# Priming the accumulator-full and modulation-full semaphores, and shifting the ScalarE and VectorE waits on them

A Trainium2 kernel in raw Bass, reviewed for correctness before it was run.

## The reference

~~~python
import math
import jax, jax.numpy as jnp
from jax import lax
import numpy as np
D_MODEL = 1024
BATCH = 1
SEQ = 512
DEPTH = 2
GRID_W = 64
CTX_LEN = 256
HEAD_DIM = 64
GQA_Q_HEADS = 8
GQA_KV_HEADS = 2
GQA_GROUP = GQA_Q_HEADS // GQA_KV_HEADS
DIFF_HEADS = 4
DIFF_V_DIM = 2 * HEAD_DIM
CONV_CH = 512
CONV_WIDTH = 31
D_FF = -(-8 * D_MODEL // (3 * 256)) * 256
Q_BLOCK = 128
ROPE_THETA = 10000.0
EPS = 1e-6
ATTN_SCALE = HEAD_DIM ** -0.5
GQA_Q_W = GQA_Q_HEADS * HEAD_DIM
GQA_KV_W = GQA_KV_HEADS * HEAD_DIM
DIFF_QK_W = DIFF_HEADS * 2 * HEAD_DIM
DIFF_V_W = DIFF_HEADS * DIFF_V_DIM
CONV_IN_W = 2 * CONV_CH
IN_WIDTHS = (GQA_Q_W, GQA_KV_W, GQA_KV_W, DIFF_QK_W, DIFF_QK_W, DIFF_V_W, CONV_IN_W)
D_IN = sum(IN_WIDTHS)
IN_OFFSETS = tuple(int(v) for v in np.cumsum(IN_WIDTHS)[:-1])
N_BRANCH = 3
kernel_name = "hybrid_gqa_diffattn_conformer_prefix_dit"
def rms_norm(x, g):
    xf = x.astype(jnp.float32)
    y = xf * lax.rsqrt(jnp.mean(xf * xf, axis=-1, keepdims=True) + EPS)
    return (y * g.astype(jnp.float32)).astype(x.dtype)
def layer_norm(x, g, b):
    xf = x.astype(jnp.float32)
    mu = jnp.mean(xf, axis=-1, keepdims=True)
    xc = xf - mu
    var = jnp.mean(xc * xc, axis=-1, keepdims=True)
    y = xc * lax.rsqrt(var + EPS) * g.astype(jnp.float32) + b.astype(jnp.float32)
    return y.astype(x.dtype)
def modulate(h, shift, scale):
    return h * (1 + scale) + shift
def axial_rope_tables(n_tokens):
    rows = n_tokens // GRID_W
    row = jnp.repeat(jnp.arange(rows, dtype=jnp.float32), GRID_W)
    col = jnp.tile(jnp.arange(GRID_W, dtype=jnp.float32), rows)
    n_freq = HEAD_DIM // 4
    inv = ROPE_THETA ** (-jnp.arange(n_freq, dtype=jnp.float32) / n_freq)
    ang = jnp.stack([row[:, None] * inv, col[:, None] * inv], axis=1)
    return jnp.cos(ang), jnp.sin(ang)
def apply_axial_rope(x, cos, sin):
    n_freq = HEAD_DIM // 4
    mid = (1,) * (x.ndim - 3)
    cb = cos.reshape((cos.shape[0],) + mid + (2, n_freq))
    sb = sin.reshape((sin.shape[0],) + mid + (2, n_freq))
    xf = x.astype(jnp.float32).reshape(x.shape[:-1] + (2, 2, n_freq))
    x1 = xf[..., 0, :]
    x2 = xf[..., 1, :]
    out = jnp.stack([x1 * cb - x2 * sb, x2 * cb + x1 * sb], axis=-2)
    return out.reshape(x.shape).astype(x.dtype)
def project_heads(p, g_q_gqa, g_k_gqa, g_q_diff, g_k_diff, rope):
    B, T, _ = p.shape
    gq, gk, gv, dq, dk, dv, cu = jnp.split(p, IN_OFFSETS, axis=-1)
    gq = rms_norm(gq.reshape(B, T, GQA_KV_HEADS, GQA_GROUP, HEAD_DIM), g_q_gqa)
    gk = rms_norm(gk.reshape(B, T, GQA_KV_HEADS, HEAD_DIM), g_k_gqa)
    gv = gv.reshape(B, T, GQA_KV_HEADS, HEAD_DIM)
    dq = rms_norm(dq.reshape(B, T, DIFF_HEADS, 2, HEAD_DIM), g_q_diff)
    dk = rms_norm(dk.reshape(B, T, DIFF_HEADS, 2, HEAD_DIM), g_k_diff)
    dv = dv.reshape(B, T, DIFF_HEADS, DIFF_V_DIM)
    if rope is not None:
        cos, sin = rope
        gq = apply_axial_rope(gq, cos, sin)
        gk = apply_axial_rope(gk, cos, sin)
        dq = apply_axial_rope(dq, cos, sin)
        dk = apply_axial_rope(dk, cos, sin)
    return gq, gk, gv, dq, dk, dv, cu
def gqa_attend(q, k, v):
    s = jnp.einsum('bqkgd,btkd->bkgqt', q * ATTN_SCALE, k).astype(jnp.float32)
    p = jax.nn.softmax(s, axis=-1).astype(v.dtype)
    return jnp.einsum('bkgqt,btkd->bqkgd', p, v)
def diff_attend(q, k, v, lam):
    s = jnp.einsum('bqhmd,bthmd->bhmqt', q * ATTN_SCALE, k).astype(jnp.float32)
    p = jax.nn.softmax(s, axis=-1)
    w = (p[:, :, 0] - lam * p[:, :, 1]).astype(v.dtype)
    return jnp.einsum('bhqt,bthe->bqhe', w, v)
def blocked_queries(fn, q):
    B, T = q.shape[:2]
    nb = T // Q_BLOCK
    qb = jnp.moveaxis(q.reshape((B, nb, Q_BLOCK) + q.shape[2:]), 1, 0)
    ob = lax.map(fn, qb)
    return jnp.moveaxis(ob, 0, 1).reshape((B, T) + ob.shape[3:])
def depthwise_conv(u, w, b):
    out = lax.conv_general_dilated(
        u, w[:, None, :].astype(u.dtype), window_strides=(1,),
        padding=[(CONV_WIDTH // 2, CONV_WIDTH // 2)],
        dimension_numbers=('NWC', 'WIO', 'NWC'),
        feature_group_count=u.shape[-1])
    return out + b
def conformer_conv(cu, w_dw, b_dw, g_ln, b_ln, w_c):
    a, g = jnp.split(cu, 2, axis=-1)
    u = a * jax.nn.sigmoid(g)
    u = depthwise_conv(u, w_dw, b_dw)
    u = jax.nn.silu(layer_norm(u, g_ln, b_ln))
    return u @ w_c
def merge_branches(h, o_gqa, o_diff, cu, lam_init, g_subln, w_a, w_b, w_dw, b_dw, g_ln, b_ln, w_c,
                   w_gate, b_gate, w_out):
    B, T, _ = h.shape
    y_a = o_gqa.reshape(B, T, GQA_Q_W) @ w_a
    o_diff = rms_norm(o_diff, g_subln) * (1.0 - lam_init)
    y_b = o_diff.reshape(B, T, DIFF_V_W) @ w_b
    y_c = conformer_conv(cu, w_dw, b_dw, g_ln, b_ln, w_c)
    gates = jax.nn.sigmoid(h @ w_gate + b_gate)
    g_a, g_b, g_c = jnp.split(gates, N_BRANCH, axis=-1)
    return (g_a * y_a + g_b * y_b + g_c * y_c) @ w_out
def swiglu(h, w_in, w_out):
    g, u = jnp.split(h @ w_in, 2, axis=-1)
    return (jax.nn.silu(g) * u) @ w_out
def setup_inputs(seed: int = 0) -> dict:
    key = jax.random.key(seed)
    ks = jax.random.split(key, 32)
    f32 = jnp.float32
    nrm = lambda k, shape, s: jax.random.normal(k, shape, f32) * s
    gain = lambda k, shape: 1.0 + 0.02 * jax.random.normal(k, shape, f32)
    L = DEPTH
    return {
        "x": nrm(ks[0], (BATCH, SEQ, D_MODEL), 1.0),
        "c": nrm(ks[1], (BATCH, D_MODEL), 1.0),
        "ctx": nrm(ks[2], (BATCH, CTX_LEN, D_MODEL), 1.0),
        "c_ctx": nrm(ks[3], (D_MODEL,), 1.0),
        "w_mod": nrm(ks[4], (L, D_MODEL, 6 * D_MODEL), 0.5 * D_MODEL ** -0.5),
        "b_mod": nrm(ks[5], (L, 6 * D_MODEL), 0.02),
        "g_norm1": gain(ks[6], (L, D_MODEL)),
        "w_in": nrm(ks[7], (L, D_MODEL, D_IN), D_MODEL ** -0.5),
        "w_gate": nrm(ks[8], (L, D_MODEL, N_BRANCH * D_MODEL), D_MODEL ** -0.5),
        "b_gate": nrm(ks[9], (L, N_BRANCH * D_MODEL), 0.02),
        "g_q_gqa": gain(ks[10], (L, HEAD_DIM)),
        "g_k_gqa": gain(ks[11], (L, HEAD_DIM)),
        "g_q_diff": gain(ks[12], (L, HEAD_DIM)),
        "g_k_diff": gain(ks[13], (L, HEAD_DIM)),
        "lambda_q1": nrm(ks[14], (L, HEAD_DIM), 0.1),
        "lambda_k1": nrm(ks[15], (L, HEAD_DIM), 0.1),
        "lambda_q2": nrm(ks[16], (L, HEAD_DIM), 0.1),
        "lambda_k2": nrm(ks[17], (L, HEAD_DIM), 0.1),
        "g_subln": gain(ks[18], (L, DIFF_V_DIM)),
        "w_dw": nrm(ks[19], (L, CONV_WIDTH, CONV_CH), CONV_WIDTH ** -0.5),
        "b_dw": nrm(ks[20], (L, CONV_CH), 0.02),
        "g_conv_ln": gain(ks[21], (L, CONV_CH)),
        "b_conv_ln": nrm(ks[22], (L, CONV_CH), 0.02),
        "w_a": nrm(ks[23], (L, GQA_Q_W, D_MODEL), GQA_Q_W ** -0.5),
        "w_b": nrm(ks[24], (L, DIFF_V_W, D_MODEL), DIFF_V_W ** -0.5),
        "w_c": nrm(ks[25], (L, CONV_CH, D_MODEL), CONV_CH ** -0.5),
        "w_out": nrm(ks[26], (L, D_MODEL, D_MODEL), D_MODEL ** -0.5),
        "g_norm2": gain(ks[27], (L, D_MODEL)),
        "w_ffn_in": nrm(ks[28], (L, D_MODEL, 2 * D_FF), D_MODEL ** -0.5),
        "w_ffn_out": nrm(ks[29], (L, D_FF, D_MODEL), D_FF ** -0.5),
    }
def reference(x, c, ctx, c_ctx, w_mod, b_mod, g_norm1, w_in, w_gate, b_gate,
              g_q_gqa, g_k_gqa, g_q_diff, g_k_diff,
              lambda_q1, lambda_k1, lambda_q2, lambda_k2, g_subln,
              w_dw, b_dw, g_conv_ln, b_conv_ln, w_a, w_b, w_c, w_out,
              g_norm2, w_ffn_in, w_ffn_out):
    n_lat = x.shape[1]
    rope = axial_rope_tables(n_lat)
    xc = ctx
    for l in range(DEPTH):
        last = l == DEPTH - 1
        lam_init = 0.8 - 0.6 * math.exp(-0.3 * l)
        lam = (jnp.exp(jnp.sum(lambda_q1[l].astype(jnp.float32) * lambda_k1[l].astype(jnp.float32)))
               - jnp.exp(jnp.sum(lambda_q2[l].astype(jnp.float32) * lambda_k2[l].astype(jnp.float32)))
               + lam_init)
        mod = jax.nn.silu(c) @ w_mod[l] + b_mod[l]
        sh1, sc1, gt1, sh2, sc2, gt2 = jnp.split(mod[:, None, :], 6, axis=-1)
        mod_c = jax.nn.silu(c_ctx) @ w_mod[l] + b_mod[l]
        csh1, csc1, cgt1, csh2, csc2, cgt2 = jnp.split(mod_c, 6, axis=-1)
        qk_gains = (g_q_gqa[l], g_k_gqa[l], g_q_diff[l], g_k_diff[l])
        branch_w = (g_subln[l], w_a[l], w_b[l], w_dw[l], b_dw[l], g_conv_ln[l], b_conv_ln[l], w_c[l],
                    w_gate[l], b_gate[l], w_out[l])
        h = modulate(rms_norm(x, g_norm1[l]), sh1, sc1)
        hc = modulate(rms_norm(xc, g_norm1[l]), csh1, csc1)
        gq, gk, gv, dq, dk, dv, cu = project_heads(h @ w_in[l], *qk_gains, rope)
        gqc, gkc, gvc, dqc, dkc, dvc, cuc = project_heads(hc @ w_in[l], *qk_gains, None)
        gk_all = jnp.concatenate([gkc, gk], axis=1)
        gv_all = jnp.concatenate([gvc, gv], axis=1)
        dk_all = jnp.concatenate([dkc, dk], axis=1)
        dv_all = jnp.concatenate([dvc, dv], axis=1)
        o_gqa = blocked_queries(lambda qb: gqa_attend(qb, gk_all, gv_all), gq)
        o_diff = blocked_queries(lambda qb: diff_attend(qb, dk_all, dv_all, lam), dq)
        y = merge_branches(h, o_gqa, o_diff, cu, lam_init, *branch_w)
        if not last:
            oc_gqa = gqa_attend(gqc, gkc, gvc)
            oc_diff = diff_attend(dqc, dkc, dvc, lam)
            yc = merge_branches(hc, oc_gqa, oc_diff, cuc, lam_init, *branch_w)
        x = x + gt1 * y
        if not last:
            xc = xc + cgt1 * yc
        x = x + gt2 * swiglu(modulate(rms_norm(x, g_norm2[l]), sh2, sc2), w_ffn_in[l], w_ffn_out[l])
        if not last:
            xc = xc + cgt2 * swiglu(modulate(rms_norm(xc, g_norm2[l]), csh2, csc2),
                                    w_ffn_in[l], w_ffn_out[l])
    return x
_drawn_inputs = setup_inputs
def setup_inputs(seed=0):
    import zlib
    import numpy as np
    out = dict(_drawn_inputs(seed))
    spreads = {}
    factors = {'g_norm1': 8.0,
     'b_gate': 8.0,
     'g_q_gqa': 8.0,
     'g_k_gqa': 8.0,
     'g_q_diff': 8.0,
     'g_k_diff': 8.0,
     'lambda_q1': 3.426,
     'lambda_k1': 4.061,
     'lambda_q2': 3.51,
     'lambda_k2': 4.711,
     'g_subln': 8.0,
     'b_dw': 8.0,
     'g_conv_ln': 8.0,
     'b_conv_ln': 8.0,
     'g_norm2': 6.657}
    for name, (base, spread) in spreads.items():
        noise = np.random.default_rng([zlib.crc32(name.encode()), seed]).standard_normal(out[name].shape)
        drawn = base * np.exp(spread * noise) if base else spread * noise
        out[name] = __import__('jax').numpy.asarray(drawn.astype(out[name].dtype))
    for name, factor in factors.items():
        out[name] = (out[name] * factor).astype(out[name].dtype)
    return out
~~~

## The kernel before

This version passed the check below.

Parts that the change does not touch are left out, as marked.

~~~python
from contextlib import ExitStack, contextmanager
import math
import numpy as np
import concourse.bass as bass
from concourse import mybir
F32 = mybir.dt.float32
F32R = mybir.dt.float32r
ALU = mybir.AluOpType
ACT = mybir.ActivationFunctionType
AX_X = mybir.AxisListType.X
P = 128
D = 1024
KC = D // P
DEPTH = 2
LAT, CTX = 512, 256
TOK = LAT + CTX
HEAD = 64
GRID_W = 64
THETA = 10000.0
EPS = 1e-6
CONV_CH, TAPS = 512, 31
CC = CONV_CH // P
PAD = TAPS // 2
TAPS4 = 8
UW = PAD + LAT + PAD + CTX + PAD + 1
D_FF = 2816
FC = D_FF // P
IN_TILES = 26
GROUPS = [(0, 8), (8, 8), (16, 6)]
MOD_GROUP = 256
MOD_GROUPS = 6 * D // MOD_GROUP
MOD_FIRST = 2 * D // MOD_GROUP
SH1, SC1, GT1, SH2, SC2, GT2 = range(6)
V_C = 0
V_BMOD = V_C + KC * 2
V_G = V_BMOD + DEPTH * 6 * KC * 2
V_BGATE = V_G + DEPTH * 2 * KC * 2
V_GQK = V_BGATE + DEPTH * 24
V_GSUB = V_GQK + DEPTH * 4
V_BDW = V_GSUB + DEPTH
V_GLN = V_BDW + DEPTH * CC
V_BLN = V_GLN + DEPTH * CC
V_LAM = V_BLN + DEPTH * CC
VECS = V_LAM + DEPTH * 4 * HEAD
K_COS, K_SIN, K_ONES, K_BLOCK, K_ID = 0, LAT, 2 * LAT, 2 * LAT + P, 2 * LAT + 2 * P
CONSTS = 2 * LAT + 3 * P
# ... lines 47 to 80 left out
def build(nc, xT, vecs, consts, wdw, w_mod, w_in, w_gate, w_br, w_out, w_fi, w_fo, out):
    x_next = nc.dram_tensor("x_next", (P, KC, LAT), F32).ap()
    with ExitStack() as ctx:
        def sb(name, shape, dt):
            return ctx.enter_context(nc.sbuf_tensor(name, shape, dt))
        sems = {}
        def S(name):
            if name not in sems:
                sems[name] = ctx.enter_context(nc.semaphore("s_" + name))
            return sems[name]
        H = sb("H", [P, 2, KC, TOK], F32R)
        RB = sb("RB", [P, 2 * KC * TOK], F32R)
        WHI = sb("WHI", [P, 2, KC * P], F32R)
        WLO = sb("WLO", [P, 2, KC * P], F32R)
        STG = sb("STG", [P, 2, KC * P], F32)
        X = sb("X", [P, KC, TOK], F32)
        M = sb("M", [P, KC * TOK + 768], F32)
        U = sb("U", [P, CC * UW], F32)
        G = sb("G", [P, TOK], F32)
        T = sb("T", [P, TOK], F32)
        R = sb("R", [P, TOK], F32)
        V = sb("V", [P, VECS], F32)
        K = sb("K", [P, CONSTS], F32)
        WDW = sb("WDW", [P, DEPTH, CC, 4 * TAPS4], F32)
        MOD = sb("MOD", [P, DEPTH, 6, KC, 2], F32)
        A = sb("A", [P, DEPTH, 2, KC, 2], F32)
        SCX = sb("SCX", [P, KC, P], F32R)
        NEGLAM = sb("NEGLAM", [P, DEPTH], F32)
        GS = sb("GS", [P, DEPTH], F32)
        EC = sb("EC", [P, 4], F32)
        NM = sb("NM", [P, 4], F32)
        L = sb("L", [P, 4], F32)
        RL = sb("RL", [P, 4], F32)
        RLN = sb("RLN", [P, 2], F32)
        v4 = lambda t, o, a, b: t[:, o:o + a * b].rearrange("p (a b) -> p a b", b=b)
        cat = lambda t, k, n=TOK: v4(t, k * n, 1, n)[:, 0, :]
        QK = RB[:, 0:4 * TOK].rearrange("p (w s t) -> p w s t", w=2, s=2)
        VT = RB[:, 4 * TOK:6 * TOK].rearrange("p (s k d) -> p s k d", s=2, k=6)
        PT = RB[:, 6 * TOK:6 * TOK + 4 * 1536].rearrange("p (b s k q) -> p b s k q", b=2, s=2, k=6)
        BR = RB[:, :].rearrange("p (s k t) -> p s k t", s=2, k=KC)
        MOD1 = MOD[:, :, :, :, :].rearrange("p l a k s -> p (l a k s)")
        MM = M[:, 0:KC * TOK].rearrange("p (k t) -> p k t", k=KC)
        PR = M[:, 0:4 * TOK].rearrange("p (n t) -> p n t", n=4)
        XG = M[:, 4 * TOK:6 * TOK].rearrange("p (n t) -> p n t", n=2)
        XS = M[:, 6 * TOK:8 * TOK].rearrange("p (n t) -> p n t", n=2)
        OSQ = M[:, 8 * TOK:9 * TOK].rearrange("p (n q) -> p n q", n=3)
        MROW = M[0:4, 8 * TOK:8 * TOK + MOD_GROUP]
        SC = v4(R, 0, KC, 2)
        LM = R[:, 16:32]
        COS, SIN = K[:, K_COS:K_COS + LAT], K[:, K_SIN:K_SIN + LAT]
        ONES, BLOCK, IDENT = (K[:, o:o + P] for o in (K_ONES, K_BLOCK, K_ID))
        ps = lambda n, w: ctx.enter_context(nc.psum_tensor(n, [P, w], F32))
# ... lines 133 to 159 left out
        def mod_here(l, b=None, g=None):
            return l == 0 and (b is not None or g < 2)
        def with_mod(per, here):
            return dict(per, tile=per["tile"] + 2, mod=1) if here else per
# ... lines 164 to 181 left out
        XW = UW - TAPS
# ... lines 183 to 189 left out
        def _(sp):
# ... lines 191 to 206 left out
            for l in range(DEPTH):
# ... lines 208 to 240 left out
                if l == 0:
                    sp.dma_start(x_next, X[:, :, 0:LAT]).then_inc(S("saved"), 16)
                    sp.wait_ge(S("saved"), 16)
                    sp.sem_inc(S("x_saved"), 1)
                else:
                    sp.dma_start(out, X[:, :, 0:LAT]).then_inc(S("stored"), 16)
                    sp.wait_ge(S("stored"), 16)
        @block.gpsimd
        def _(pool):
            c = Counts()
            def split(n):
# ... lines 252 to 255 left out
                c.step("tile")
            pool.sem_inc(S("w_split"), 2)
            nc.gpsimd.memset(U[:, :], 0.0).then_inc(S("u_zero"), 1)
            nc.gpsimd.memset(EC[:, 0:1], EPS).then_inc(S("ec"), 1)
# ... lines 260 to 297 left out
        def _(pe):
# ... lines 299 to 303 left out
            def close_acc(mm):
                mm.then_inc(S("acc_full"), 1)
                c.step("acc")
            def open_aux():
# ... lines 308 to 331 left out
            def mod_group():
                pe.wait_ge(S("mod_row"), c.at("mod") + 1)
                for q in range(2):
                    s, _ = c.pair("tile")
                    pe.wait_ge(S("w_split"), c.at("tile") + 3)
                    for k in range(4):
                        for w in (WHI, WLO):
                            mm = nc.tensor.matmul(sco[0][:, 0:MOD_GROUP], SCX[:, 4 * q + k, :],
                                                  w[:, s, k * MOD_GROUP:(k + 1) * MOD_GROUP],
                                                  start=(q == k == 0 and w is WHI), stop=(q == 1 and k == 3 and w is WLO))
                    mm.then_inc(S("mod_full"), 1)
                    c.step("tile")
                c.step("mod")
            def turn_mod():
                pe.wait_ge(S("mod_row"), c.at("mod") + 1)
                pe.wait_ge(S("mod_sum"), c.at("mod"))
                pe.sem_inc(S("pe_turn"), 1)
                for k in range(2):
                    t = nc.tensor.transpose(sco[1][:, 4 * k:4 * k + 4], MROW[:, k * P:(k + 1) * P], IDENT[0:4, 0:4])
# ... lines 351 to 406 left out
            for l in range(DEPTH):
                norm(l, 0, TOK)
                wide, slim = ranges(l, True), ranges(l, False)
                n = n_tok(l)
                tile(KC, H, wide, ready=("h_ready", 2 * KC * l))
                tile(KC, H, wide, between=lambda: head_sums(1, TOK, 2, 3))
                turn_v(0, 1, 2)
                for maps, per in ((1, per_gqa(l)), (2, per_diff(l))):
                    if maps == 1:
                        c.step("qk", 1)
                    with c.repeat(pe, 4, per):
                        if maps == 1:
                            tile(KC, H, slim)
                            tile(KC, H, slim, between=lambda: head_sums(0, n, *range(nr(l), 2 * nr(l))))
                            c.step("qk", 1)
                        else:
                            tile(KC, H, slim)
                            tile(KC, H, wide, between=lambda: head_sums(0, n, *range(2, 2 + nr(l))))
                            tile(KC, H, wide, between=lambda: head_sums(1, TOK, 2, 3))
                            tile(KC, H, slim, between=lambda: turn_v(0, nr(l), nr(l) + 1))
                            c.step("qk", 2)
                        pe.wait_ge(S("qk"), c.at("qk"))
                        if maps == 2:
                            wait_read(pe, c, "aux", 1, 2)
                        items = attention_items(l, maps)
                        ahead = 2 if maps == 1 else 1
                        def scores(i):
                            side, q, k0, _ = items[i]
                            for m in range(maps):
                                score(side if maps == 1 else m, q, k0)
                        done = 0
                        for i in range(ahead):
                            scores(i)
                        for i, (side, q, k0, blk) in enumerate(items):
                            if i + ahead < len(items):
                                scores(i + ahead)
                            turn_probs((i * maps) % 4, k0)
                            if (i % 2 == 0 and i) or i == len(items) - 1:
                                for blk in ([i // 2 - 1] if i % 2 == 0 else [i // 2]):
                                    k0 = items[2 * blk][2]
                                    if maps == 2 and blk:
                                        sub_sums(blk - 1)
                                    since = 0 if i % 2 else (2 if items[i][2] == 0 else 1)
                                    weigh(blk, k0, since)
                        if maps == 2:
                            sub_sums(nb(l) - 1)
                for b in range(3):
                    for j in range(1):
                        with c.repeat(pe, KC, per_merge(l, b)):
                            if mod_here(l, b=b):
                                mod_group()
                            tile(KC, H, slim, between=turn_mod if mod_here(l, b=b) else None)
                            tile(CC, BR[:, :, 4 * (b % 2):4 * (b % 2) + 4, :], slim,
                                 ready=(("bsplit", 8 * l + 4 * b) if b < 2 else ("c_split", CC * l)))
                    if b == 1:
                        w = LAT if l == 0 else LAT // 2
                        for k in range(2):
                            c.step("lsum")
                            pe.wait_ge(S("lsum"), c.at("lsum"))
                            for a, w in conv_halves(l):
                                close_acc(nc.tensor.matmul(open_acc()[:, 0:w], ONES, U[:, a:a + w], start=True, stop=True))
                with c.repeat(pe, 4, per_out(l)):
                    for s in range(2):
                        tile(KC, H, slim, ready=("msplit", KC * l))
                norm(l, 1, n)
                for g, (k0, m) in enumerate(GROUPS):
                    with c.repeat(pe, m, per_ffn(l, g)):
                        for s in range(2):
                            if s == 0 and mod_here(l, g=g):
                                mod_group()
                            tile(KC, H, slim, ready=(("h_ready", 2 * KC * l + KC) if s == 0 and g == 0 else None),
                                 between=turn_mod if s == 0 and mod_here(l, g=g) else None)
                    with c.repeat(pe, 4, per_out(l)):
                        for s in range(2):
                            tile(m, BR, slim, ready=("mid_chunks", 1 + FC * l + k0) if s == 0 else None)
        @block.scalar
        def _(act):
            c = Counts()
            def wait_acc():
                b, n = c.pair("acc")
                act.wait_ge(S("acc_full"), c.at("acc") + 1)
                c.step("acc")
                return b
            def wait_aux():
                b, n = c.pair("aux")
                act.wait_ge(S("aux_full"), c.at("aux") + 1)
                c.step("aux")
                return b
            def settle():
                act.sem_inc(S("act_turn"), 1)
            def hi(n=KC * P):
                s, k = c.pair("tile")
                act.wait_ge(S(f"w_load{s}"), k * 16 + 16)
                for name, done in (("acc_full", c.at("acc")), ("mod_full", c.at("modt"))):
                    if not isinstance(done, int) or done > 0:
                        act.wait_ge(S(name), done)
                nc.scalar.activation(WHI[:, s, 0:n], STG[:, s, 0:n], ACT.Copy).then_inc(S("w_hi"), 1)
                c.step("tile")
            def fn(dst, src, f, sem=None, **kw):
                ins = nc.scalar.activation(dst, src, f, **kw)
                if sem:
                    ins.then_inc(S(sem), 1)
                return ins
            def exp_set():
                nc.scalar.preload_act_table_set("natural_log_exp_and_others")
            def evac_norm(l, p, rngs, g):
                for a, w in rngs:
                    b = wait_acc()
                    fn(XG[:, p, a:a + w], acc[b][:, 0:w], ACT.Identity, scale=V[:, V_GQK + 4 * l + g:V_GQK + 4 * l + g + 1], bias=EC[:, 2:3], sem="xgw")
                    fn(XS[:, p, a:a + w], acc[b][:, 0:w], ACT.Square, sem=f"acc_free{b}")
            def finish_norm(p, n, is_q):
                for a, w in halves(n):
                    b = wait_aux()
                    fn(R[:, a:a + w], aux[b][:, 0:w], ACT.Ln, scale=1.0 if is_q else 1.0 / HEAD,
                       bias=EC[:, 1:2] if is_q else EC[:, 0:1], sem=f"aux_free{b}")
                    act.wait_ge(S(f"aux_free{b}"), c.pair("aux", -1)[1] + 2)
                fn(R[:, 0:n], R[:, 0:n], ACT.Exp, scale=-0.5, sem="rs")
                c.step("rs")
                c.step("y")
                act.wait_ge(S("y"), c.at("y"))
                fn(QK[:, 0 if is_q else 1, 0, 0:n], XG[:, p, 0:n], ACT.Copy, sem="qhi")
                c.step("qk")
            def evac_v(p, rngs):
                for a, w in rngs:
                    b = wait_acc()
                    fn(XG[:, p, a:a + w], acc[b][:, 0:w], ACT.Copy, sem=f"acc_free{b}")
            def finish_v():
                for a in range(2):
                    b = wait_aux()
                    fn(VT[:, 0, 3 * a:3 * a + 3, :], v4(aux[b], 0, 3, P), ACT.Copy, sem="vhi")
            def evac_conv_a(l, ch, rngs):
                act.wait_ge(S("u_zero"), l + 1)
                for a, w in rngs:
                    b = wait_acc()
                    ps_ = conv_pieces(a, w)
                    for k, (s, o, m) in enumerate(ps_):
                        settle()
                        fn(U[:, bass.ds(ch * UW + (PAD + o), m)], acc[b][:, s - a:s - a + m], ACT.Copy,
                           sem=f"acc_free{b}" if k == len(ps_) - 1 else "ua")
            def evac_conv_g(p, rngs):
                for a, w in rngs:
                    b = wait_acc()
                    fn(XS[:, p, a:a + w], acc[b][:, 0:w], ACT.Sigmoid, sem=f"acc_free{b}")
            def exp(k, k0):
                s, _ = c.pair("sc")
                slot = k % 4
                n = TOK if k0 == 0 else CTX
                act.wait_ge(S("max"), c.at("sc") + 1)
                fn(PR[:, slot, 0:n], sco[s][:, 0:n], ACT.Exp, bias=NM[:, slot:slot + 1], accum_out=L[:, slot:slot + 1], sem="exp")
                c.step("sc")
            def turned_hi(blk, half, k0):
                for a in range(2 if k0 == 0 else 1):
                    b = wait_aux()
                    kk = slice(3 * a, 3 * a + 3) if k0 == 0 else slice(4, 6)
                    m = 3 if k0 == 0 else 2
                    fn(PT[:, blk % 2, 0, kk, half * P:half * P + P], v4(aux[b], 0, m, P), ACT.Copy, sem="pth")
            def mod_group(first):
                act.wait_ge(S("mod_turned"), c.at("mod") + 1)
                act.wait_ge(S("mod_full"), c.at("modt", 2))
                fn(MROW[:, :], sco[0][0:4, 0:MOD_GROUP], ACT.Copy, sem="mod_row")
                c.step("mod")
                c.step("modt", 2)
            def mod_steps():
                hi()
                before = c.n["modt"]
                c.step("modt", 1)
                hi()
                c.n["modt"] = before
                mod_group(0)
            def per_merge_act(l, b):
                return dict(per_merge(l, b), modt=2 * mod_here(l, b=b))
            def norm(l, k, n):
                exp_set()
                if (l, k) != (0, 0):
                    for j in range(KC):
                        fn(MM[:, j, 0:n], X[:, j, 0:n], ACT.Square, sem="nsq")
                for i, (a, w) in enumerate(halves(n)):
                    b = wait_acc()
                    fn(R[:, a:a + w], acc[b][:, 0:w], ACT.Ln, scale=1.0 / D, bias=EC[:, 0:1], sem=f"acc_free{b}")
                    act.wait_ge(S(f"acc_free{b}"), c.pair("acc", -1)[1] + 2)
                fn(R[:, 0:n], R[:, 0:n], ACT.Exp, scale=-0.5, sem="nrs")
                for j in range(KC):
                    c.step("ntm")
                    act.wait_ge(S("ntm"), c.at("ntm"))
                    for a, w, s in stream_pieces(0, n):
                        sh = MOD[:, l, SH1 if k == 0 else SH2, j, s:s + 1]
                        fn(MM[:, j, a:a + w], MM[:, j, a:a + w], ACT.Identity, scale=A[:, l, k, j, s:s + 1], bias=sh, sem="naf")
                        c.step("naf")
                    act.wait_ge(S("naf"), c.at("naf"))
                    fn(H[:, 0, j, 0:n], MM[:, j, 0:n], ACT.Copy, sem="nhi")
            act.sem_inc(S("exp"), 2)
            act.sem_inc(S("acc_free0"), 1)
            act.sem_inc(S("acc_free1"), 1)
            act.sem_inc(S("aux_free0"), 1)
            act.sem_inc(S("aux_free1"), 1)
            act.wait_ge(S("vecs"), 16)
            act.wait_ge(S("ec"), 3)
            act.sem_inc(S("mod_row"), 1)
            act.sem_inc(S("mod_turned"), 1)
            fn(SC[:, :, :], v4(V, V_C, KC, 2), ACT.Silu, sem="silu_c")
            act.wait_ge(S("silu_c"), 1)
            act.wait_ge(S("scx_zero"), 1)
            fn(SCX[:, :, 0:2], SC[:, :, :], ACT.Copy, sem="scx_hi")
            exp_set()
            c.step("lam", 2)
            act.wait_ge(S("lam"), 4)
            fn(LM[:, 8:12], LM[:, 0:4], ACT.Exp, sem="lam_exp")
            act.wait_ge(S("x"), 16)
            hi()
            with c.repeat(act, MOD_FIRST, dict(tile=2, mod=1, modt=2)) as i:
                hi()
                fn(MM[:, i, :], X[:, i, :], ACT.Square, sem="nsq")
                mod_done = c.n.get("modt", 0)
                c.step("modt", 1)
                hi()
                c.n["modt"] = mod_done
                mod_group(0)
            for l in range(DEPTH):
                wide, slim = ranges(l, True), ranges(l, False)
                n = n_tok(l)
                if l:
                    act.wait_ge(S("x_done"), l)
                norm(l, 0, TOK)
                hi()
                if l:
                    act.wait_ge(S("glu"), c.at("glu") + 1)
                evac_norm(l, 1, wide, 1)
                hi()
                evac_v(0, wide)
                finish_norm(1, TOK, False)
                finish_v()
                if l:
                    act.wait_ge(S("x_saved"), l)
                with c.repeat(act, 4, per_gqa(l)) as j:
                    hi()
                    act.wait_ge(S("qk"), c.at("qk"))
                    evac_norm(l, 0, slim, 0)
                    hi()
                    finish_norm(0, n, True)
                    evac_conv_a(l, j, slim)
                    items = [(hp, q, k0, hp * nb(l) + m) for hp in range(2) for q, k0, m in qtiles(l)]
                    exp(0, items[0][2])
                    for i, (hp, q, k0, blk) in enumerate(items):
                        if i + 1 < len(items):
                            exp(i + 1, items[i + 1][2])
                        turned_hi(blk, i % 2, k0)
                        if (i % 2 == 0 and i) or i == len(items) - 1:
                            w = i // 2 - 1 if i % 2 == 0 else i // 2
                            side, q0 = items[2 * w][0], items[2 * w][1]
                            b = wait_acc()
                            rows = slice(side * HEAD, side * HEAD + HEAD)
                            settle()
                            fn(X[rows, j, q0:q0 + 256], acc[b][rows, 0:256], ACT.Copy, sem=f"acc_free{b}")
                with c.repeat(act, 4, per_diff(l)) as h:
                    hi()
                    act.wait_ge(S("qk"), c.at("qk"))
                    evac_norm(l, 0, slim, 2)
                    hi()
                    act.wait_ge(S("glu"), c.at("glu") + 1)
                    c.step("glu", per_diff(l)["glu"])
                    evac_norm(l, 1, wide, 3)
                    finish_norm(0, n, True)
                    hi()
                    act.wait_ge(S("qk"), c.at("qk"))
                    evac_v(0, wide)
                    finish_norm(1, TOK, False)
                    hi()
                    finish_v()
                    act.wait_ge(S("qk"), c.at("qk"))
                    evac_conv_g(1, slim)
                    exp_set()
                    items = [(0, q, k0, m) for q, k0, m in qtiles(l)]
                    exp(0, items[0][2])
                    exp(1, items[0][2])
                    def sub(w):
                        b = wait_acc()
                        q0 = items[2 * w][1]
# ... lines 684 to 686 left out
                    for i, (_, q, k0, blk) in enumerate(items):
# ... lines 688 to 695 left out
                        turned_hi(blk, i % 2, k0)
                        if (i % 2 == 0 and i) or i == len(items) - 1:
                            w = i // 2 - 1 if i % 2 == 0 else i // 2
                            if w:
# ... lines 700 to 711 left out
                        act.wait_ge(S("bsplit"), 8 * (l + 1))
                        for ch in range(CC):
                            fn(XC(l, ch), U[:, 0:conv_width(l)], ACT.Identity, scale=EC[:, 2:3],
                               bias=V[:, V_BDW + CC * l + ch:V_BDW + CC * l + ch + 1], sem="cbias")
                    with c.repeat(act, KC, per_merge_act(l, b)) as j:
                        if mod_here(l, b=b):
                            mod_steps()
                        hi(CC * P)
                        for i, (a, w) in enumerate(slim):
                            bb, m = c.pair("acc", -1 if l else -2)
                            act.wait_ge(S(f"acc_free{bb}"), m + 2)
                            b_ = wait_acc()
                            settle()
                            fn(G[:, a:a + w], acc[b_][:, 0:w], ACT.Sigmoid,
                               bias=V[:, bass.ds(j + (V_BGATE + 24 * l + 8 * b), 1)], sem=f"acc_free{b_}")
                        hi()
                        c.step("acc", nr(l))
                    if b == 1:
                        w0 = conv_width(l)
                        exp_set()
                        c.step("acc", 2)
                        for ch in range(CC):
                            c.step("lcen")
                            act.wait_ge(S("lcen"), c.at("lcen"))
                            fn(US(l, ch), XC(l, ch), ACT.Square, sem="lsq")
                        for a, w in conv_halves(l):
                            b_ = wait_acc()
                            fn(U[:, UW + a:UW + a + w], acc[b_][:, 0:w], ACT.Ln, scale=1.0 / CONV_CH, bias=EC[:, 0:1], sem=f"acc_free{b_}")
                            act.wait_ge(S(f"acc_free{b_}"), c.pair("acc", -1)[1] + 2)
                        fn(U[:, UW:UW + w0], U[:, UW:UW + w0], ACT.Exp, scale=-0.5, sem="lrs")
                        for ch in range(CC):
                            o = CC * l + ch
                            c.step("lnx")
                            act.wait_ge(S("lnx"), c.at("lnx"))
                            fn(XC(l, ch), XC(l, ch), ACT.Silu, scale=V[:, V_GLN + o:V_GLN + o + 1], bias=V[:, V_BLN + o:V_BLN + o + 1], sem="lsw")
                            c.step("lsw")
                            act.wait_ge(S("lsw"), c.at("lsw"))
                            for s, o, m in conv_pieces(0, n):
                                fn(BR[:, 0, ch, s:s + m], X1[:, ch * XW + o:ch * XW + o + m], ACT.Copy, sem="chi")
                c.step("mdone", 1)
                act.wait_ge(S("mdone"), c.at("mdone"))
                for k in range(KC):
                    fn(H[:, 0, k, 0:n], MM[:, k, 0:n], ACT.Copy, sem="mhi")
                with c.repeat(act, 4, per_out(l)):
                    for s in range(2):
                        hi()
                        c.step("acc", nr(l))
                c.step("xres", 1)
                act.wait_ge(S("xres"), c.at("xres"))
                norm(l, 1, n)
                for g, (k0, m) in enumerate(GROUPS):
                    with c.repeat(act, m, dict(per_ffn(l, g), modt=2 * mod_here(l, g=g))) as f:
                        if mod_here(l, g=g):
                            mod_steps()
                        hi()
                        for i, (a, w) in enumerate(slim):
                            bb, m_ = c.pair("acc", -1 if l else -2)
                            act.wait_ge(S(f"acc_free{bb}"), m_ + 2)
                            b_ = wait_acc()
                            fn(G[:, a:a + w], acc[b_][:, 0:w], ACT.Silu, sem=f"acc_free{b_}")
                        hi()
                        for i, (a, w) in enumerate(slim):
                            c.step("acc")
                            wait_read(act, c, "acc", 1)
                            settle()
                            fn(BR[:, 0, f, a:a + w], T[:, a:a + w], ACT.Copy, sem="midh")
                    last = l == DEPTH - 1 and g == len(GROUPS) - 1
                    with c.repeat(act, 3 if last else 4, per_out(l)):
                        for s in range(2):
                            hi()
                            c.step("acc", nr(l))
                    if last:
                        hi()
        @block.vector
        def _(dve):
            c = Counts()
            def wait_acc():
                b, n = c.pair("acc")
                dve.wait_ge(S("acc_full"), c.at("acc") + 1)
                c.step("acc")
                return b
            def own(name, ins, k=1):
                ins.then_inc(S(name), 1)
                c.step(name)
                dve.wait_ge(S(name), c.at(name))
            def tt(dst, a, b, op):
                return nc.vector.tensor_tensor(dst, a, b, op)
            def heads(p, n, nrs, is_q):
                c.step("acc", nrs)
                wait_read(dve, c, "acc", *range(1, nrs + 1))
                dve.sem_inc(S("dve_turn"), 1)
                own("rope", nc.vector.stream_shuffle(G[:, 0:LAT], XG[:, p, 0:LAT], [(k + 16) % 32 for k in range(32)]))
                tt(G[:, 0:LAT], G[:, 0:LAT], SIN, ALU.mult).then_inc(S("rope"), 1)
                tt(XG[:, p, 0:LAT], XG[:, p, 0:LAT], COS, ALU.mult).then_inc(S("rope"), 1)
                c.step("rope", 2)
                dve.wait_ge(S("rope"), c.at("rope"))
                tt(XG[:, p, 0:LAT], XG[:, p, 0:LAT], G[:, 0:LAT], ALU.add).then_inc(S("rope2"), 1)
                c.step("rope2")
                dve.wait_ge(S("rope2"), c.at("rope2"))
                c.step("rs")
                dve.wait_ge(S("rs"), c.at("rs"))
                tt(XG[:, p, 0:n], XG[:, p, 0:n], R[:, 0:n], ALU.mult).then_inc(S("y"), 1)
                c.step("y")
                dve.wait_ge(S("y"), c.at("y"))
                c.step("qhi")
                dve.wait_ge(S("qhi"), c.at("qhi"))
                w = 0 if is_q else 1
                tt(QK[:, w, 1, 0:n], XG[:, p, 0:n], QK[:, w, 0, 0:n].bitcast(F32), ALU.subtract).then_inc(S("qk"), 1)
                c.step("qk")
            def values():
                for a in range(2):
                    b, n = c.pair("aux")
                    c.step("aux")
                    c.step("vhi")
                    dve.wait_ge(S("vhi"), c.at("vhi"))
                    tt(VT[:, 1, 3 * a:3 * a + 3, :], v4(aux[b], 0, 3, P), VT[:, 0, 3 * a:3 * a + 3, :].bitcast(F32),
                       ALU.subtract).then_inc(S(f"aux_free{b}"), 1)
            def maximum(k, k0):
                s, _ = c.pair("sc")
                n = TOK if k0 == 0 else CTX
                dve.wait_ge(S("scored"), c.at("sc") + 1)
                nc.vector.tensor_reduce(NM[:, k % 4:k % 4 + 1], sco[s][:, 0:n], AX_X, ALU.max, negate=True).then_inc(S("max"), 1)
                c.step("sc")
            def turned_lo(blk, half, k0):
                for a in range(2 if k0 == 0 else 1):
                    b, n = c.pair("aux")
                    c.step("aux")
                    c.step("pth")
                    dve.wait_ge(S("pth"), c.at("pth"))
                    kk = slice(3 * a, 3 * a + 3) if k0 == 0 else slice(4, 6)
                    m = 3 if k0 == 0 else 2
                    q = slice(half * P, half * P + P)
                    tt(PT[:, blk % 2, 1, kk, q], v4(aux[b], 0, m, P), PT[:, blk % 2, 0, kk, q].bitcast(F32),
                       ALU.subtract).then_inc(S(f"aux_free{b}"), 1)
            def mod_group(g):
                c.step("mod")
                dve.wait_ge(S("mod_turned"), c.at("mod") + 1)
                dst = MOD1[:, bass.ds(g * 4, 4)].rearrange("p (k s) -> p k s", s=2)
                src = v4(sco[1], 0, 2, 4)
                bias = V[:, bass.ds(g * 4 + V_BMOD, 4)].rearrange("p (k s) -> p k s", s=2)
                tt(dst, src[:, :, 0:2], bias, ALU.add).then_inc(S("mod_part"), 1)
                dve.wait_ge(S("mod_part"), c.at("mod"))
                tt(dst, src[:, :, 2:4], dst, ALU.add).then_inc(S("mod_sum"), 1)
            def norm(l, k, n):
                dve.wait_ge(S("mod_sum"), c.at("mod") + 1)
                nc.vector.scalar_tensor_tensor(
                    A[:, l, k, :, :], MOD[:, l, SC1 if k == 0 else SC2, :, :], 1.0,
                    v4(V, V_G + (2 * l + k) * KC * 2, KC, 2), ALU.add, ALU.mult).then_inc(S("mod_gain"), 1)
                c.step("acc", 2)
                if (l, k) != (0, 0):
                    for j in range(1, KC):
                        dve.wait_ge(S("nsq"), c.at("nsq", j + 1))
                        own("nadd", tt(MM[:, 0, 0:n], MM[:, 0, 0:n], MM[:, j, 0:n], ALU.add))
                    c.step("nsq", KC)
                c.step("nrs")
                dve.wait_ge(S("nrs"), c.at("nrs"))
                def lo(j):
# ... lines 869 to 889 left out
            for name in ("madd", "glu", "mod_sum", "mid_chunks", "mid_half"):
                dve.sem_inc(S(name), 1)
            dve.wait_ge(S("vecs"), 16)
            dve.wait_ge(S("consts"), 16)
# ... lines 894 to 919 left out
            for l in range(DEPTH):
# ... lines 921 to 945 left out
                with c.repeat(dve, 4, per_diff(l)) as h:
# ... lines 947 to 969 left out
                    for i, (_, q, k0, blk) in enumerate(items):
# ... lines 971 to 983 left out
                        turned_lo(blk, i % 2, k0)
                        if (i % 2 == 0 and i) or i == len(items) - 1:
                            w = i // 2 - 1 if i % 2 == 0 else i // 2
                            if w:
# ... lines 988 to 1037 left out
                for ch in range(CC):
                    dve.sem_inc(S("lcen"), 1)
                c.step("acc", 2)
                for ch in range(1, CC):
# ... lines 1042 to 1064 left out
                dve.wait_ge(S("madd"), c.at("madd") + 1)
                dve.sem_inc(S("mdone"), 1)
                for k in range(KC):
                    c.step("mhi")
# ... lines 1069 to 1074 left out
                all_evacuated()
                dve.sem_inc(S("xres"), 1)
                norm(l, 1, n)
                for g, (k0, m) in enumerate(GROUPS):
# ... lines 1079 to 1096 left out
                    all_evacuated()
                dve.sem_inc(S("x_done"), 1)
def kernel(**inputs):
    import concourse.bacc as _bacc
# ... lines 1101 to 1141 left out
    col = np.tile(np.arange(GRID_W, dtype=f32), LAT // GRID_W)
# ... lines 1143 to 1152 left out
    ins = {k: nc.dram_tensor("in_" + k, v.shape, F32, kind="ExternalInput").ap() for k, v in arrays.items()}
    out = nc.dram_tensor("out_x", (P, KC, LAT), F32, kind="ExternalOutput").ap()
# ... lines 1155 to 1159 left out
~~~

## The change

The change gives `acc_full` and `mod_full` an initial credit of one from the ScalarE prologue, as is already done for `mod_row`, `mod_turned` and the `acc_free` pair. Every wait on the two semaphores is raised by one to match. `hi` can then always issue both waits, without the special case that skipped a wait for zero, and the meaning of each wait stays as it was.

~~~diff
--- before.py
+++ after.py
@@ -483,9 +483,9 @@
         def _(act):
             c = Counts()
             def wait_acc():
                 b, n = c.pair("acc")
-                act.wait_ge(S("acc_full"), c.at("acc") + 1)
+                act.wait_ge(S("acc_full"), c.at("acc") + 2)
                 c.step("acc")
                 return b
             def wait_aux():
                 b, n = c.pair("aux")
@@ -496,11 +496,10 @@
                 act.sem_inc(S("act_turn"), 1)
             def hi(n=KC * P):
                 s, k = c.pair("tile")
                 act.wait_ge(S(f"w_load{s}"), k * 16 + 16)
-                for name, done in (("acc_full", c.at("acc")), ("mod_full", c.at("modt"))):
-                    if not isinstance(done, int) or done > 0:
-                        act.wait_ge(S(name), done)
+                act.wait_ge(S("acc_full"), c.at("acc") + 1)
+                act.wait_ge(S("mod_full"), c.at("modt") + 1)
                 nc.scalar.activation(WHI[:, s, 0:n], STG[:, s, 0:n], ACT.Copy).then_inc(S("w_hi"), 1)
                 c.step("tile")
             def fn(dst, src, f, sem=None, **kw):
                 ins = nc.scalar.activation(dst, src, f, **kw)
@@ -561,9 +560,9 @@
                     m = 3 if k0 == 0 else 2
                     fn(PT[:, blk % 2, 0, kk, half * P:half * P + P], v4(aux[b], 0, m, P), ACT.Copy, sem="pth")
             def mod_group(first):
                 act.wait_ge(S("mod_turned"), c.at("mod") + 1)
-                act.wait_ge(S("mod_full"), c.at("modt", 2))
+                act.wait_ge(S("mod_full"), c.at("modt", 2) + 1)
                 fn(MROW[:, :], sco[0][0:4, 0:MOD_GROUP], ACT.Copy, sem="mod_row")
                 c.step("mod")
                 c.step("modt", 2)
             def mod_steps():
@@ -601,8 +600,10 @@
             act.sem_inc(S("aux_free1"), 1)
             act.wait_ge(S("vecs"), 16)
             act.wait_ge(S("ec"), 3)
             act.sem_inc(S("mod_row"), 1)
+            act.sem_inc(S("acc_full"), 1)
+            act.sem_inc(S("mod_full"), 1)
             act.sem_inc(S("mod_turned"), 1)
             fn(SC[:, :, :], v4(V, V_C, KC, 2), ACT.Silu, sem="silu_c")
             act.wait_ge(S("silu_c"), 1)
             act.wait_ge(S("scx_zero"), 1)
@@ -786,9 +787,9 @@
         def _(dve):
             c = Counts()
             def wait_acc():
                 b, n = c.pair("acc")
-                dve.wait_ge(S("acc_full"), c.at("acc") + 1)
+                dve.wait_ge(S("acc_full"), c.at("acc") + 2)
                 c.step("acc")
                 return b
             def own(name, ins, k=1):
                 ins.then_inc(S(name), 1)
~~~

## The check

The check is the build for the chip, then a run in the instruction-level simulator with its race detector on. The run must end, and the outputs must be finite and agree with the reference within bounds. The ways it can end:

A. it passes
B. a data race: two accesses to the same memory (SBUF, PSUM or DRAM) that nothing orders, a PSUM bank conflict among them
C. a semaphore race: a wait that different increments can meet, or an increment or clear that is not ordered with a wait and can change what the wait sees
D. deadlock or hang: instructions wait on each other for ever, whether the build finds the cycle, the simulator stops, or the run times out
E. NaN or inf turns up in an output or on the way
F. wrong values: finite, but they differ from the reference by more than the check allows
G. a read of memory that was never written or still holds another tile's data, or an access out of bounds
H. the build refuses the kernel: no space, an operand or instruction that the hardware rules do not allow, or a check of the builder such as low-precision accumulation
I. the chip stops the program with an error

## The review, before the run

The change touches no buffer, shape, address or arithmetic. What can break is the count on two semaphores, the ordering of two new increments, and the orderings that depend on them.

**Counts on `acc_full`.** PE adds one per closed bank in `close_acc`. ScalarE now adds one in its prologue. The n-th close (from zero) brings the value to n + 2.
- Both consumers now wait for `c.at("acc") + 2`, so bank n is read only after its own close. Before, the value was n + 1 against a wait of `+ 1`.
- `hi` must see that all accumulators counted so far are closed before it overwrites `WHI`. The old wait was `c.at("acc")`. The new one is `c.at("acc") + 1` against a value one higher, so the WHI and WLO reuse distance is unchanged.
- `Counts` is not stepped by the credit, so loop bases and `c.repeat` strides stay as they were.

**Counts on `mod_full`.** PE adds one per half group, two per group.
- `mod_group` on ScalarE waits for `c.at("modt", 2) + 1`. For group 0 that is 3, which is the credit plus two halves.
- In `mod_steps` and the first loop, `modt` is stepped by one before the second `hi`. For group 0 the wait is 2, which is the credit plus the first half.
- The first `hi` of trip i waits for 2i + 1, and 2i halves plus the credit give exactly that.

**Start-up.** With counters at zero, the first `hi` waits for 1 on both semaphores. Both credits come earlier in the same ScalarE stream, before `act.wait_ge(S("x"), 16)`, so this cannot block. A credit placed after that `hi` would deadlock; this one does not.

**Order of the credit against PE's increments.** This is the main suspicion, because each semaphore now has two incrementing engines. The question is whether PE could increment first.
- `mod_row` alone does not settle it, because its `sem_inc` stands just before the two new ones.
- PE's `mod_group` also waits `pe.wait_ge(S("w_split"), c.at("tile") + 3)`. GpSimd primes that semaphore with 2, so the value 3 needs the first split.
- The split subtracts the high part that `hi` writes and signals with `w_hi`. `hi` follows the credits in ScalarE program order.
- The chain is therefore credit, `hi`, split, PE matmul, PE increment.
- The first accumulator close is the layer-0 norm. It reduces the `nsq` squares made inside the ScalarE loop, after that same `hi`.
- `mod_turned` already has this form: ScalarE primes it, PE increments it in `turn_mod`, and ScalarE and VectorE wait on it. It passed the race detector before.

**Expression types.** `c.at(...)` can be an integer or a loop expression. Adding a constant to either was already done in `c.at("acc") + 1` and `c.at("mod") + 1`. Dropping the `isinstance` test adds only immediate waits that are already satisfied.

**Dependent orderings.** `acc_free`, `aux_free`, `scored`, `mod_row` and `mod_sum` are untouched. PSUM handover from PE to ScalarE or VectorE still goes through the same close, and the return path through the same `acc_free{b}` increments. No bank is read earlier, so no new collision or stale read appears.

**Numerics and uninitialised data.** No operand, scale or dtype changes. `MROW`, `SCX` and the weight halves are written and read in the same order as before.

**Least trusted place.** The omitted lines could hold a direct wait on `acc_full` or `mod_full` that was not raised by one. It would pass one close too early and race with PE. The visible PE code only increments the two semaphores. The visible ScalarE code reaches `acc_full` only through `wait_acc` and `hi`, and the visible VectorE code only through its own `wait_acc`. `mod_full` is waited on only in `hi` and `mod_group`. GpSimd's split comes after `hi`, which waits on both, and SP stages weights, so neither has a visible reason to wait on them directly. `wait_read` evidently concerns the free side, as its use after `c.step("acc")` shows.

Chances: A 88%, B 3%, C 4%, D 2%, E 0.5%, F 1%, G 0.5%, H 0.9%, I 0.1%.

Forecast: A

## The result

The version passed the check.

## Which parts matter

Each of these was run through the same check:

- the change without its part at lines 487 to 487 (from `act.wait_ge(S("acc_full"), c.at("acc") + 1)`) of the kernel before: read memory that it had not written, or went out of bounds ("RuntimeError: Attempt to read data for psum tensor acc0 (id: 1) accessed memory that's uninitialized")
- the change without its part at lines 500 to 502 (from `for name, done in (("acc_full", c.at("acc")), ("mod_full", c.at("modt"`) of the kernel before: failed with a data race ("RaceCondition: Single-core race (core 0) / WRITE(WHI) without proper synchronization with prior op READ(WHI) which is PE instruction #1, but this WRITE is only synchronized with PE instructions through #0. / Prior Instruction I-1470 :  PE Matmult wait:S[s_w_split]>=R[PE_tmp_1467] out=[dt.float32@sco0_set:[[1024, 128], [1, 256]]] in=[dt.float32r@WHI_set:[[2048, 128], [1, 256]], dt.float32r@SCX_set:[[1024, 128], [1, 128]]] start_tensor_calc=True stop_tensor_calc=False tile_size=(128, 128) tile_position=(0, 0) ")
- the change without its part at lines 565 to 565 (from `act.wait_ge(S("mod_full"), c.at("modt", 2))`) of the kernel before: failed with a data race ("PsumBankConflict: PSUM bank conflict (core 0): Activation READ(sco0) and the earlier PE WRITE(sco0) both use PSUM bank 4, partitions 0-31, and nothing orders them: the earlier instruction is PE instruction #16 and engine Activation is only synchronized with PE instructions through #8. Two engines may not access one 2048-byte PSUM bank within the same 32-partition quadrant at the same time, reads included and whether or not their bytes overlap (here partitions 0-127 on PE and 0-3 on Activation): the bank is one single-ported RAM per partition and the hard")

## Why

The change adds one credit to `acc_full` and `mod_full` and raises every visible wait on them by one. The version passed, and three runs, each with one part of the raise put back, all failed, so at least these three parts are needed.

**ScalarE `wait_acc`.** PE adds one per closed bank through `mm.then_inc(S("acc_full"), 1)`. With the credit, the first close brings the value to 2, and `act.wait_ge(S("acc_full"), c.at("acc") + 2)` waits for 2 at count zero. With the old `+ 1`, the credit alone meets that wait. The run without this part ended with "Attempt to read data for psum tensor acc0 (id: 1) accessed memory that's uninitialized". The message names no engine; by the count it is a ScalarE read ahead of the first close.

**`hi` and the `WHI` slots.** `hi` refills a slot that PE may still be reading. In the first loop and in `mod_steps`, `modt` is stepped by one before the second `hi`, so that `hi` must see the first half of the group finished. At count 1 it now waits for `c.at("modt") + 1`, which is 2: the credit plus one half. The old wait of 1 is met by the credit. The run without this part failed with "WRITE(WHI) without proper synchronization with prior op READ(WHI)", and the prior instruction is a matmul into `sco0`. The `acc_full` wait in the same part needs the same shift. That run stopped at the modulation side, so the `acc_full` side by itself is not run.

**ScalarE `mod_group`.** It copies `sco[0]` to `MROW` after both halves. PE runs four `k` steps with two weights each, so a half is eight matmuls and a group is sixteen. For group 0, `c.at("modt", 2) + 1` is 3, the credit plus two halves. The old wait of 2 is the credit plus one half. The run without this part reported a PSUM bank conflict on `sco0`: the earlier write was "PE instruction #16" and Activation was "only synchronized with PE instructions through #8". The gap is exactly one half.

**Where the credits stand.** Both `sem_inc` lines come in the ScalarE prologue, before the first `hi`. That `hi` waits for 1 on both semaphores at count zero, and the credits already supply it. After the first `hi` they would block ScalarE at a wait that only its own later code, or PE work needing that `hi`, could meet. That placement is not run.

**Credits against PE's increments.** Each semaphore now has increments from ScalarE and PE. The `mod_row` prime stands just before the credits, so it does not order them. PE's `mod_group` also waits on `w_split` for `c.at("tile") + 3`, while GpSimd primes it with 2, so PE needs at least one further increment. That increment appears to follow a split of a tile `hi` has written, hence the credits, but the body of `split` is left out. The passing run shows that the race detector accepted the order; it does not name the chain.

**What is not settled.** No run put back the VectorE `wait_acc` alone, dropped either credit, or restored only the skip for zero. By the same count, a VectorE wait left at `+ 1` would be met one close early. The left-out lines may hold further waits on these semaphores; the pass only shows that none of them broke the check.

## On a chip

The Trainium skill's PSUM page says that the first kernel in a fresh process reads 0.0 from PSUM and that nothing resets it within a process, so the early `acc0` read of the first variant need not announce itself on a chip as it did in the simulator. The same page says that a same-bank, same-quadrant collision raises an error with status 1004, while data may be wrong near the edge of the overlap even without it. Nothing shown ran any version on a chip.

## The review in hindsight

The forecast was right. The deciding step was the count with real numbers: "For group 0 that is 3, which is the credit plus two halves" and "For group 0 the wait is 2, which is the credit plus the first half". The runs bear out both: with one unit less, the synchronisation stopped at PE instruction #8 of 16 in one run, and a write to `WHI` was not ordered behind an earlier PE read in the other.

The review also asked a second question, whether PE could increment before the credit, and saw that `mod_row` could not order the two.

There is a flaw of wording. "The split subtracts the high part that `hi` writes and signals with `w_hi`" is stated as fact, though the body of `split` is left out, and so is the PE `norm` behind the claim about the first accumulator close. So is the PE line behind "PE increments it in `turn_mod`". These are inferences from names and from the visible waits. The review named omitted direct waits as its least trusted place but did not count these three steps among the things it could not see.

## What to carry to other kernels

When a semaphore gets an initial credit, list every wait on it, on every engine, and redo each with numbers for the first trip: a wait left at its old value can be met one producer step early. How that shows depends on what the wait guarded; here it was an unwritten read, an unordered overwrite of an input and a PSUM bank conflict. Check also that the credit stands before the first wait that needs it, and name what orders it before the other engine's first increment.
